# A change to a kernel

A Trainium2 kernel in Tile. Each change is traced through the code before it is run; then its result is given, and at the end why.

## The inputs

From the reference program:

~~~python
D_MODEL = 1024
BATCH = 1
SEQ = 256
DEPTH = 2
MEM_LEN = 256
D_RG = 1024
RG_BLOCKS = 4
RG_BLOCK = D_RG // RG_BLOCKS
RG_C = 8.0
CONV_W = 4
D_ML = 1024
ML_HEADS = 4
ML_HEAD_DIM = D_ML // ML_HEADS
ML_CHUNK = 128
D_XA = 1024
XA_HEADS = 4
XA_HEAD_DIM = D_XA // XA_HEADS
N_BRANCH = 3
N_IN = 2 * D_RG + 2 * D_ML + 2 * ML_HEADS + D_XA + N_BRANCH * D_MODEL
D_FF = 3584
N_EXPERTS = 8
TOP_K = 2
MOE_BLOCK = 128
N_DENSE = (DEPTH + 1) // 2
N_MOE = DEPTH // 2
EPS = 1e-6
kernel_name = "hybrid_rglru_mlstm_memxattn_moe"
~~~

The reference program's inputs, by name, type and shape:

~~~text
x: float32 [1, 256, 1024]
mem: float32 [1, 256, 1024]
norm_mix_g: float32 [2, 1024]
w_in: float32 [2, 1024, 8200]
conv_rg_w: float32 [2, 4, 1024]
conv_rg_b: float32 [2, 1024]
rg_w_a: float32 [2, 4, 256, 256]
rg_b_a: float32 [2, 1024]
rg_w_x: float32 [2, 4, 256, 256]
rg_b_x: float32 [2, 1024]
rg_lambda: float32 [2, 1024]
conv_ml_w: float32 [2, 4, 1024]
conv_ml_b: float32 [2, 1024]
ml_w_q: float32 [2, 4, 256, 256]
ml_w_k: float32 [2, 4, 256, 256]
ml_w_v: float32 [2, 4, 256, 256]
ml_b_i: float32 [2, 4]
ml_b_f: float32 [2, 4]
ml_norm_g: float32 [2, 1024]
mem_norm_g: float32 [2, 1024]
w_kv: float32 [2, 1024, 2048]
w_br_rg: float32 [2, 1024, 1024]
w_br_ml: float32 [2, 1024, 1024]
w_br_xa: float32 [2, 1024, 1024]
b_merge: float32 [2, 3072]
w_out: float32 [2, 1024, 1024]
norm_ffn_g: float32 [2, 1024]
ffn_w1: float32 [1, 1024, 3584]
ffn_w3: float32 [1, 1024, 3584]
ffn_w2: float32 [1, 3584, 1024]
router_w: float32 [1, 1024, 8]
router_b: float32 [1, 8]
moe_w1: float32 [1, 8, 1024, 3584]
moe_w3: float32 [1, 8, 1024, 3584]
moe_w2: float32 [1, 8, 3584, 1024]
final_norm_g: float32 [1024]
~~~

## The kernel

This version passes the check below. Parts that the changes do not touch are left out, as marked.

~~~python
from contextlib import ExitStack
import concourse.bass as bass
import concourse.tile as tile
from concourse import mybir
from concourse._compat import with_exitstack
F32 = mybir.dt.float32
F32R = mybir.dt.float32r
I32 = mybir.dt.int32
U32 = mybir.dt.uint32
AF = mybir.ActivationFunctionType
OP = mybir.AluOpType
AX = mybir.AxisListType
P = 128
T = 256
D = 1024
KB = D // P
L = 2
H = 4
HD = 256
FF = 3584
NF = FF // 512
NE = 8
EPS = 1e-6
BIG = 1.0e4
RAWS = 6
PARTS = 5
PAD = 128
WS_AT = (16, 48)
WM_AT = (0, 0)
EVERY = 3
AHEAD = ((1, 0, 0), (3, 0, 0), (1, 0, 1), (3, 0, 1), (2, 0, 0))
PER = 160
(V_NORM, V_RGW, V_RGB, V_BA, V_BX, V_LAM, V_MLW, V_MLB, V_MLG, V_MEMG, V_BM, V_FFN) = (
    0, 8, 40, 48, 56, 64, 72, 104, 112, 120, 128, 152)
V_FIN = L * PER
V_BI = V_FIN + 8
V_RB = V_BI + 8 * L
NV = V_RB + NE
C_ID, C_TS, C_TI, C_MB, C_IO = 0, 128, 256, 384, 512
NC_ = C_IO + T
S_Q, S_U, S_AX, S_AY, S_G, S_K, S_BR, S_OUT = 0, 2, 4, 6, 8, 14, 16, 22
@with_exitstack
def trunk(ctx, tc, xT, memT, vecs, consts, lin, linm, gif, bdw, rtw, f1, f3, f2, e1, e3, e2, out):
    nc = tc.nc
    cp = ctx.enter_context(tc.tile_pool(name="cp", bufs=1))
    up = ctx.enter_context(tc.tile_pool(name="up", bufs=10))
    wp = ctx.enter_context(tc.tile_pool(name="wp", bufs=2))
    gp = ctx.enter_context(tc.tile_pool(name="gp", bufs=2))
    sp = ctx.enter_context(tc.tile_pool(name="sp", bufs=2))
    pp = ctx.enter_context(tc.tile_pool(name="pp", bufs=4, space=bass.MemoryType.PSUM))
    seq = [0]
    st = None
    def nm(s):
        seq[0] += 1
        return f"{s}{seq[0]}"
    def view(t, shape, at):
        size = 1
        for n in shape[1:]:
            size *= n
        t = t[:, at:at + size]
        n = [0, 0] + list(shape[2:])
        if len(shape) == 3:
            return t.rearrange("p (a b) -> p a b", b=n[2])
        if len(shape) == 4:
            return t.rearrange("p (a c b) -> p a c b", c=n[2], b=n[3])
        return t
    def unit(dt=F32, shape=(P, KB, T), name="u"):
        return up.tile(list(shape), dt, tag="u", name=nm(name))
    def bank(tag="mm"):
        return pp.tile([P, 512], F32, tag=tag, name=nm(tag))
    def small(shape, tag, dt=F32, bufs=2):
        return sp.tile(list(shape), dt, tag=tag, name=nm(tag), bufs=bufs)
    def scr(shape, dt=F32):
        return small(shape, "t2", dt, bufs=3)
    act = nc.scalar.activation
    dve = nc.vector
    stt = nc.vector.scalar_tensor_tensor
    vec = cp.tile([P, NV], F32, name="vec")
    con = cp.tile([P, NC_], F32, name="con")
    x = cp.tile([P, KB, T], F32, name="x")
    ident = con[:, C_ID:C_ID + P]
    ones = cp.tile([P, P], F32, name="ones")
    def lcol(l, off, b):
        return vec[:, l * PER + off + b:l * PER + off + b + 1]
    def mm(o, lhsT, rhs, start, stop, **kw):
        nc.tensor.matmul(o, lhsT, rhs, start=start, stop=stop, **kw)
    def transpose(o, i):
        n = i.shape[0]
        nc.tensor.transpose(o, i, con[0:n, C_ID:C_ID + n])
    def passes(o, wh, wl, xh, xl, first, last, **kw):
        mm(o, wh, xh, first, False, **kw)
        mm(o, wh, xl, False, False, **kw)
        mm(o, wl, xh, False, last, **kw)
    def split(hi, lo, src):
        act(hi, src, AF.Copy)
        dve.tensor_sub(lo, src, hi.bitcast(F32))
    def wload(src):
        halves = []
        for hf in range(2):
            raw = wp.tile(list(src.shape)[1:], F32, tag="raw", name=nm("raw"), bufs=RAWS)
            nc.sync.dma_start(raw, src[hf])
            halves.append(raw)
        return halves
    def half(shape, tag, at):
        return view(wp.tile([P, 1024 + PAD], F32R, tag=tag, name=nm(tag), bufs=PARTS), shape, at)
    def wsplit(src, at):
        shape = list(src.shape)
        hi, lo = half(shape, "whi", at[0]), half(shape, "wlo", at[1])
        split(hi, lo, src)
        return hi, lo
    def gated(shape):
        return [gp.tile(list(shape), F32R, tag=tag, name=nm(tag), bufs=2) for tag in ("gh_", "gl_")]
    def ws_half(raw, xh, xl, ps):
        for h in range(2):
            wh, wl = wsplit(raw[:, h * 4:(h + 1) * 4], WS_AT)
            for j in range(2):
                for k in range(4):
                    kk = h * 4 + k
                    passes(ps[:, j * T:(j + 1) * T], wh[:, k, j * P:(j + 1) * P], wl[:, k, j * P:(j + 1) * P],
                           xh[:, kk], xl[:, kk], kk == 0 and j == 0, kk == KB - 1, skip_group_check=True)
    def ws_slab(src, xh, xl, done):
        raw = wload(src)
        for hf in range(2):
            ps = bank()
            ws_half(raw[hf], xh, xl, ps)
            done(hf * 2, ps)
    def wm_slab(src, xh, xl, done):
        raw = wload(src)
        pss = [bank(), bank()]
        for q in range(4):
            wh, wl = wsplit(raw[q // 2][:, (q % 2) * 2:(q % 2 + 1) * 2], WM_AT)
            for t in range(2):
                for k in range(2):
                    kk = q * 2 + k
                    passes(pss[t], xh[:, kk, t * P:(t + 1) * P], xl[:, kk, t * P:(t + 1) * P], wh[:, k], wl[:, k],
                           kk == 0, kk == KB - 1)
        for t in range(2):
            done(t, pss[t])
    def recip_sqrt(o, src, scale, shape):
        s = scr(shape)
        act(s, src, AF.Sqrt, bias=eps, scale=scale)
        dve.reciprocal(o, s)
    def rstd_of(src):
        sq = unit(name="sq")
        ps = bank("ax")
        for b in range(0, KB, 2):
            act(sq[:, b:b + 2], src[:, b:b + 2], AF.Square)
            dve.tensor_add(sq[:, b], sq[:, b], sq[:, b + 1])
            mm(ps[:, :T], ones, sq[:, b], b == 0, b == KB - 2)
        r = small((P, T), "rstd", bufs=1)
        recip_sqrt(r, ps[:, :T], 1.0 / D, (P, T))
        return r
    def norm_split(src, gcol):
        r = rstd_of(src)
        hi = unit(F32R, name="nh")
        lo = unit(F32R, name="nl")
        for b in range(KB):
            t = small((P, T), "nt", bufs=2)
            stt(t, src[:, b], gcol(b), r, op0=OP.mult, op1=OP.mult)
            split(hi[:, b], lo[:, b], t)
        return hi, lo
    def log1p(o, t, shape, tag):
# ... lines 163 to 170 left out
        for c in (15.0, 13.0, 11.0, 9.0, 7.0, 5.0, 3.0):
            stt(a, a, 1.0 / c, s2, op0=OP.add, op1=OP.mult)
        stt(o, a, 1.0, s, op0=OP.add, op1=OP.mult)
        dve.tensor_scalar_mul(o, o, 2.0)
    def mem_load(l):
        m = unit(name="mem")
        for b in range(0, KB, 4):
            nc.sync.dma_start(m[:, b:b + 4], memT[:, b:b + 4])
        return m
    def mem_split(l, m):
# ... lines 181 to 183 left out
        ps = bank("ax")
        for b in range(0, KB, 2):
            act(sq[:, b:b + 2], m[:, b:b + 2], AF.Square)
            for k in (b, b + 1):
                dve.tensor_scalar_mul(m[:, k], m[:, k], lcol(l, V_MEMG, k))
            split(mh[:, b:b + 2], ml[:, b:b + 2], m[:, b:b + 2])
            dve.tensor_add(sq[:, b], sq[:, b], sq[:, b + 1])
            mm(ps[:, :T], ones, sq[:, b], b == 0, b == KB - 2)
        r = small((P, T), "mrstd", bufs=1)
        recip_sqrt(r, ps[:, :T], 1.0 / D, (P, T))
        kT = unit(name="kT")
        v = unit(shape=(P, 2, D), name="v")
        rt = small((P, 2), "mrt", bufs=1)
        return mh, ml, r, rt, sq, kT, v
    def kv_slab(l, st, i):
        mh, ml, r, rt, sq, kT, v = st
        if i < 2:
            def done(b, ps):
                for j in range(2):
                    dve.tensor_mul(kT[:, i * 4 + b + j], ps[:, j * T:(j + 1) * T], r)
            ws_slab(lin[l, S_K + i], mh, ml, done)
            if i == 1:
                ps = bank("ax")
                for t in range(2):
                    for b in range(0, KB, 2):
                        mm(ps[:, t:t + 1], sq[:, b, t * P:(t + 1) * P], ones[:, 0:1], b == 0, b == KB - 2)
                recip_sqrt(rt, ps[:, 0:2], 1.0 / D, (P, 2))
        else:
            s = slice((i - 2) * 512, (i - 1) * 512)
            wm_slab(linm[l, i], mh, ml, lambda t, ps: act(v[:, t, s], ps, AF.Copy, scale=rt[:, t:t + 1]))
    def to_unit(dst, base):
        return lambda b, ps: act(dst[:, base + b:base + b + 2], ps.rearrange("p (b t) -> p b t", b=2), AF.Copy)
    def attention(l, kT, v, q, yh, yl):
        for h in range(H):
            ps = bank("ax")
# ... lines 219 to 221 left out
            ps3 = ps.rearrange("p (t m) -> p t m", t=2)
            mx = small((P, 2), "amx")
            dve.tensor_reduce(mx, ps3, op=OP.max, axis=AX.X)
            nb = small((P, 2), "anb")
            dve.tensor_scalar_mul(nb, mx, -1.0 / 16.0)
            p = scr((P, 2, T))
            sm = small((P, 2), "asm")
            for t in range(2):
                act(p[:, t], ps3[:, t], AF.Exp, bias=nb[:, t:t + 1], scale=1.0 / 16.0, accum_out=sm[:, t:t + 1])
            rs = small((P, 2), "ars")
            dve.reciprocal(rs, sm)
            for t in range(2):
                dve.tensor_scalar_mul(p[:, t], p[:, t], rs[:, t:t + 1])
            pt = bank("ax")
            for m in range(2):
                for t in range(2):
# ... lines 238 to 245 left out
    def conv(dst, src, l, wo, bo):
        for b in range(KB):
            act(dst[:, b], src[:, b], AF.Identity, bias=lcol(l, bo, b), scale=lcol(l, wo + 24, b))
            for k in (2, 1, 0):
                s = 3 - k
                stt(dst[:, b, s:], src[:, b, :T - s], lcol(l, wo + 8 * k, b), dst[:, b, s:], op0=OP.mult, op1=OP.add)
    def bd_load(i, l):
        raw = wp.tile([P, 4, 2, 256], F32, tag="raw", name=nm("raw"), bufs=RAWS)
        nc.sync.dma_start(raw, bdw[l, i])
        return raw
    def pair(src):
        hi, lo = gated((P, 2, T))
        split(hi, lo, src)
        return hi, lo
    def bd_cm(w, g, s):
        ps = bank("ax")
        for j in range(2):
            c = slice(j * P, (j + 1) * P)
            for ib in range(2):
                passes(ps[:, j * T:(j + 1) * T], w[0][:, g, ib, c], w[1][:, g, ib, c], s[0][:, ib], s[1][:, ib],
                       ib == 0, ib == 1)
        return ps
    def bd_tm(ps, w, g, s, t, j):
        tk = slice(t * P, (t + 1) * P)
        for ib in range(2):
            passes(ps[:, j * 256:(j + 1) * 256], s[0][:, ib, tk], s[1][:, ib, tk], w[0][:, g, ib], w[1][:, g, ib],
                   ib == 0, ib == 1)
    def rg_a(l):
        lam = vec[:, l * PER + V_LAM:l * PER + V_LAM + 8]
        n = small((P, 8), "lmn")
        t = small((P, 8), "lmt")
        o = small((P, 8), "lmo")
        stt(n, lam, -1.0, lam, op0=OP.mult, op1=OP.max)
        act(t, n, AF.Exp, scale=-1.0)
        log1p(o, t, (P, 8), "lp")
        dve.tensor_scalar(n, lam, -1.0, 0.0, op0=OP.mult, op1=OP.max)
        dve.tensor_add(o, o, n)
        dve.tensor_scalar_mul(o, o, 8.0)
        return o
    def rglru(l, ax):
# ... lines 286 to 303 left out
        act(a, r, AF.Exp, scale=-1.0)
# ... lines 305 to 313 left out
        return xc
    def rg_out(l, xc, ay, yh, yl):
        for s in (slice(0, 4), slice(4, 8)):
            dve.tensor_mul(xc[:, s], xc[:, s], ay[:, s])
            split(yh[:, s], yl[:, s], xc[:, s])
    def mlstm(l, u, zps, o, yh, yl):
# ... lines 320 to 330 left out
        act(t, n, AF.Exp, scale=-1.0)
        log1p(ls, t, (P, 2, H), "lz")
        stt(ls, zf, 0.0, ls, op0=OP.min, op1=OP.subtract)
# ... lines 334 to 345 left out
        M = small((4, 256), "zM", bufs=1)
# ... lines 347 to 354 left out
        pt = bank("ax")
# ... lines 356 to 361 left out
        act(em, em, AF.Exp, scale=-1.0)
# ... lines 363 to 409 left out
        WT = []
        pden = bank("ax")
        for c in range(2):
# ... lines 413 to 416 left out
            E = scr((P, H, P))
# ... lines 418 to 469 left out
        for b in range(0, KB, 2):
# ... lines 471 to 474 left out
            for j in range(2):
                g = lcol(l, V_MLG, b + j)
                act(yh[:, b + j], ps[:, j * T:(j + 1) * T], AF.Copy, scale=g)
                stt(yl[:, b + j], ps[:, j * T:(j + 1) * T], g, yh[:, b + j].bitcast(F32), op0=OP.mult, op1=OP.subtract)
    def merge(l, br, hh, hl, yh, yl, mg, first):
        for s in range(2):
            rg = wload(lin[l, S_G + 2 * br + s])
            rb = wload(lin[l, S_BR + 2 * br + s])
            for hf in range(2):
                b = s * 4 + hf * 2
                pg = bank()
                ws_half(rg[hf], hh, hl, pg)
                sg = scr((P, 2, T))
                for j in range(2):
                    act(sg[:, j], pg[:, j * T:(j + 1) * T], AF.Sigmoid, bias=lcol(l, V_BM + 8 * br, b + j))
                pb = bank()
                ws_half(rb[hf], yh, yl, pb)
                pb3 = pb.rearrange("p (b t) -> p b t", b=2)
                if first:
                    dve.tensor_mul(mg[:, b:b + 2], sg, pb3)
                else:
                    dve.tensor_mul(sg, sg, pb3)
                    dve.tensor_add(mg[:, b:b + 2], mg[:, b:b + 2], sg)
    def mixer(l, kv, hh, hl, before, after):
        u = unit(name="mu")
        for s in range(2):
            ws_slab(lin[l, S_U + s], hh, hl, to_unit(u, 4 * s))
        gw = small((P, KB, 8), "gw", bufs=1)
        nc.scalar.dma_start(gw, gif[l])
        gh = half((P, KB, P), "whi", WS_AT[0])
        gl = half((P, KB, P), "wlo", WS_AT[1])
        nc.gpsimd.memset(gh.bitcast(F32), 0.0)
        nc.gpsimd.memset(gl.bitcast(F32), 0.0)
        split(gh[:, :, 0:8], gl[:, :, 0:8], gw)
        zps = bank("ax")
        for k in range(KB):
            passes(zps[:, :T], gh[:, k], gl[:, k], hh[:, k], hl[:, k], k == 0, k == KB - 1)
        zT = small((8, T), "zrw", bufs=1)
        dve.tensor_copy(zT, zps[0:8, :T])
# ... lines 514 to 517 left out
        for s in range(2):
            ws_slab(lin[l, S_Q + s], hh, hl, to_unit(q, 4 * s))
        xh = unit(F32R, name="xah")
        xl = unit(F32R, name="xal")
        attention(l, kv[0], kv[1], q, xh, xl)
        o = unit(shape=(P, 2, D), name="o")
        for s in range(2):
            wm_slab(linm[l, s], hh, hl, lambda t, ps: act(o[:, t, s * 512:(s + 1) * 512], ps, AF.Sigmoid))
        mh = unit(F32R, name="mlh")
        ml = unit(F32R, name="mll")
        mlstm(l, u, zps, o, mh, ml)
        ax = unit(name="ax")
        for s in range(2):
            ws_slab(lin[l, S_AX + s], hh, hl, to_unit(ax, 4 * s))
        xc = rglru(l, ax)
        ay = unit(name="ay")
        for s in range(2):
            ws_slab(lin[l, S_AY + s], hh, hl, lambda b, ps: act(
                ay[:, s * 4 + b:s * 4 + b + 2], ps.rearrange("p (b t) -> p b t", b=2), AF.Gelu_apprx_tanh))
        mg = unit(name="mg")
        merge(l, 2, hh, hl, xh, xl, mg, True)
        rh = unit(F32R, name="rgh")
        rl = unit(F32R, name="rgl")
        rg_out(l, xc, ay, rh, rl)
        merge(l, 1, hh, hl, mh, ml, mg, False)
        merge(l, 0, hh, hl, rh, rl, mg, False)
        if l == 0:
            nonlocal st
# ... lines 546 to 548 left out
        for b in range(0, KB, 2):
            split(gh_[:, b:b + 2], gl_[:, b:b + 2], mg[:, b:b + 2])
        before(mg)
        raws = [wload(lin[l, S_OUT + s]) for s in range(2)]
        for b in range(0, KB, 2):
            ps = bank()
# ... lines 555 to 557 left out
    def ffn(l, hh, hl):
        ys = [bank("ax") for _ in range(4)]
        def second(c, gs):
            raw = wload(f2[c])
            for j in range(4):
                wh, wl = wsplit(raw[j // 2][:, j % 2], WS_AT)
                gh, gl = gs[j // 2]
                for d in range(KB):
                    o = ys[d // 2][:, (d % 2) * T:(d % 2 + 1) * T]
                    passes(o, wh[:, d * P:(d + 1) * P], wl[:, d * P:(d + 1) * P], gh[:, j % 2], gl[:, j % 2],
                           c == 0 and j == 0 and d % 2 == 0, c == NF - 1 and j == 3, skip_group_check=True)
        pend = None
        for c in range(NF):
            r1 = wload(f1[c])
            r3 = wload(f3[c])
            gs = []
            for hf in range(2):
                p1 = bank()
                ws_half(r1[hf], hh, hl, p1)
                s1 = scr((P, 512))
                act(s1, p1, AF.Silu)
                p3 = bank()
                ws_half(r3[hf], hh, hl, p3)
                dve.tensor_mul(s1, s1, p3)
                gh, gl = gated((P, 2, T))
                split(gh, gl, s1.rearrange("p (b t) -> p b t", b=2))
                gs.append((gh, gl))
            if pend is not None:
                second(*pend)
            pend = (c, gs)
        second(*pend)
        for d in range(0, KB, 2):
            dve.tensor_add(x[:, d:d + 2], x[:, d:d + 2], ys[d // 2].rearrange("p (b t) -> p b t", b=2))
    def moe_in(l):
        rw = small((P, KB, NE), "gw", bufs=1)
        nc.scalar.dma_start(rw, rtw)
        for b in range(KB):
            dve.tensor_scalar_mul(rw[:, b], rw[:, b], lcol(l, V_FFN, b))
# ... lines 596 to 598 left out
        def after(b0):
            for b in (b0, b0 + 1):
                for t in range(2):
                    tk = slice(t * P, (t + 1) * P)
                    transpose(xt[t][b // 4][:, (b % 4) * P:(b % 4 + 1) * P], x[:, b, tk])
                    mm(pl[:, t * NE:(t + 1) * NE], x[:, b, tk], rw[:, b], b == 0 and t == 0, b == KB - 1,
                       skip_group_check=True)
            if b0 % 4 == 2:
                for t in range(2):
                    jk = scr((P, 512))
                    act(jk, xt[t][b0 // 4], AF.Square, accum_out=ss[:, t, b0 // 4:b0 // 4 + 1])
        return pl, xt, ss, after
    def moe(l, pl, xt, ss):
        count = [0]
        ahead = {}
        comb = []
        def eload(w, e, c, every):
            if (w, e, c) in ahead:
                return ahead.pop((w, e, c))
            src = (e1, e2, e3)[w - 1][e, c]
            halves = []
            for hf in range(2):
                count[0] += 1
                shape = list(src.shape)[1:]
                if count[0] % every == 0:
                    raw = unit(shape=shape, name="rawu")
                else:
                    raw = wp.tile(shape, F32, tag="raw", name=nm("raw"), bufs=RAWS)
                nc.sync.dma_start(raw, src[hf])
                halves.append(raw)
            return halves
        for key in AHEAD:
            ahead[key] = eload(*key, 2)
        dve.tensor_add(ss[:, :, 0], ss[:, :, 0], ss[:, :, 1])
        r = small((P, 2), "mr", bufs=1)
        recip_sqrt(r, ss[:, :, 0], 1.0 / D, (P, 2))
        lg = small((P, 2, NE), "lg", bufs=1)
        v8 = small((P, 2, 8), "v8", bufs=1)
        i8 = small((P, 2, 8), "i8", U32, bufs=1)
        fi = small((P, 2, 8), "fi", bufs=1)
        rb = vec[:, V_RB:V_RB + NE]
        for t in range(2):
            stt(lg[:, t], pl[:, t * NE:(t + 1) * NE], r[:, t:t + 1], rb, op0=OP.mult, op1=OP.add)
            dve.max(v8[:, t], lg[:, t])
            dve.max_index(i8[:, t], v8[:, t], lg[:, t])
        dve.tensor_copy(fi, i8)
        mask = small((P, 2, NE), "mk", bufs=1)
        ge = small((P, 2, NE), "ge", bufs=1)
        o1 = small((P, 2, NE), "o1", bufs=1)
        io = con[:, C_IO:C_IO + NE]
        for t in range(2):
            dve.tensor_scalar(mask[:, t], io, fi[:, t, 0:1], None, op0=OP.is_equal)
            dve.tensor_scalar(o1[:, t], io, fi[:, t, 1:2], None, op0=OP.is_equal)
        dve.tensor_add(mask, mask, o1)
        pc = bank()
        ts_ = con[:, C_TS:C_TS + P]
        mm(pc[:, 0:16], ts_, mask.rearrange("p t e -> p (t e)"), True, False, skip_group_check=True)
        mm(pc[:, 8:16], ones, mask[:, 0], False, True, skip_group_check=True)
        pm = small((P, 2, NE), "pm", bufs=1)
        stt(pm, pc[:, 0:16].rearrange("p (t e) -> p t e", t=2), 1.0, mask, op0=OP.add, op1=OP.mult)
        dve.tensor_scalar_add(pm, pm, -1.0)
        hth = unit(F32R, (P, 2, D), "hth")
        htl = unit(F32R, (P, 2, D), "htl")
        for t in range(2):
            for g in range(2):
                o = slice(g * 512, (g + 1) * 512)
                act(hth[:, t, o], xt[t][g], AF.Copy, scale=r[:, t:t + 1])
                stt(htl[:, t, o], xt[t][g], r[:, t:t + 1], hth[:, t, o].bitcast(F32), op0=OP.mult, op1=OP.subtract)
        gt = small((P, 2, 2), "gt", bufs=1)
        gd = small((P, 2, 1), "gd", bufs=1)
# ... lines 669 to 673 left out
        for t in range(2):
            dve.tensor_sub(ge[:, t], mask[:, t], o1[:, t])
            dve.tensor_scalar_mul(ge[:, t], ge[:, t], gt[:, t, 0:1])
            stt(ge[:, t], o1[:, t], gt[:, t, 1:2], ge[:, t], op0=OP.mult, op1=OP.add)
        def select(sel, e, t, base):
            dve.tensor_scalar(sel, con[:, C_IO + base:C_IO + base + P], pm[:, t, e:e + 1], None, op0=OP.is_equal)
        def counts():
            pc = bank()
            for t in range(2):
                mm(pc[:, 0:8], ones, mask[:, t], t == 0, t == 1)
            cnt = small((P, 16), "cnt", bufs=1)
            cnti = small((P, 16), "cnti", I32, bufs=1)
            dve.tensor_copy(cnt[:, 0:8], pc[:, 0:8])
            dve.tensor_reduce(cnt[:, 8:9], cnt[:, 0:8], op=OP.max, axis=AX.X)
            dve.tensor_copy(cnti[:, 0:9], cnt[:, 0:9])
            return cnti
        def gather(pr):
            sel = scr((P, 2, 2, P), F32R)
            for t in range(2):
                for j in range(2):
                    select(sel[:, t, j], 2 * pr + j, t, 0)
            xh = unit(F32R, (P, KB, 256), "Xh")
            xl = unit(F32R, (P, KB, 256), "Xl")
            for b in range(0, KB, 2):
                ps = bank()
                for j in range(2):
                    o = ps[:, j * 256:(j + 1) * 256]
                    for n, src in enumerate((hth, htl)):
                        for t in range(2):
                            mm(o, src[:, t, (b + j) * P:(b + j + 1) * P], sel[:, t].rearrange("p e c -> p (e c)"),
                               n == 0 and t == 0, n == 1 and t == 1)
                for j in range(2):
                    o = ps[:, j * 256:(j + 1) * 256]
                    g = lcol(l, V_FFN, b + j)
                    act(xh[:, b + j], o, AF.Copy, scale=g)
                    stt(xl[:, b + j], o, g, xh[:, b + j].bitcast(F32), op0=OP.mult, op1=OP.subtract)
            return xh, xl, sel
        def scatter(pr, sel):
            sT = small((P, 2, T), "selT", F32R, bufs=1)
            gs = small((P, 2), "gs")
            ps = bank()
            pg = bank()
            for j in range(2):
                for t in range(2):
                    transpose(ps[:, j * T + t * P:j * T + (t + 1) * P], sel[:, t, j].bitcast(F32))
                for t in range(2):
                    mm(pg[:, j:j + 1], sel[:, t, j].bitcast(F32), ge[:, t, 2 * pr + j:2 * pr + j + 1], t == 0, t == 1)
            act(sT, ps.rearrange("p (e t) -> p e t", e=2), AF.Copy)
            dve.tensor_copy(gs, pg[:, 0:2])
            return sT, gs
        def wm(raw, xh, xl, cs, ps):
            for q in range(4):
                wh, wl = wsplit(raw[q // 2][:, (q % 2) * 2:(q % 2 + 1) * 2], WM_AT)
                for k in range(2):
                    kk = q * 2 + k
                    passes(ps, xh[:, kk, cs], xl[:, kk, cs], wh[:, k], wl[:, k], kk == 0, kk == KB - 1)
        def second(e, c, gT, ys, sc):
            raw = eload(2, e, c, EVERY)
            gh, gl = gT
            for j in range(4):
                wh, wl = wsplit(raw[j // 2][:, j % 2], WM_AT)
                for n in range(2):
                    passes(ys[n], gh[:, j], gl[:, j], wh[:, n * 512:(n + 1) * 512], wl[:, n * 512:(n + 1) * 512],
                           c == 0 and j == 0, c == NF - 1 and j == 3)
            if c == NF - 1:
                comb.append((e, ys, sc))
        def combine(e, ys, sc):
            sT, gs = sc
            yu = unit(F32R, (P, 2, 2, 512))
            yh, yl = yu[:, 0], yu[:, 1]
            for n in range(2):
                yg = scr((P, 512))
                dve.tensor_scalar_mul(yg, ys[n], gs[:, e % 2:e % 2 + 1])
                split(yh[:, n], yl[:, n], yg)
            for d in range(0, KB, 2):
                ps = bank()
                for j in range(2):
                    n, q = divmod(d + j, 4)
                    o = ps[:, j * T:(j + 1) * T]
                    mm(o, yl[:, n, q * P:(q + 1) * P], sT[:, e % 2], True, False)
                    mm(o, yh[:, n, q * P:(q + 1) * P], sT[:, e % 2], False, True)
                dve.tensor_add(x[:, d:d + 2], x[:, d:d + 2], ps.rearrange("p (b t) -> p b t", b=2))
        pend = sc = None
        X = gather(0)
        for e in range(NE):
            if e % 2 == 0 and e:
                X = Xn
            xh, xl, sel = X
            cs = slice((e % 2) * P, (e % 2 + 1) * P)
            ys = None
            for c in range(NF):
                r1 = eload(1, e, c, EVERY)
                r3 = eload(3, e, c, EVERY)
                p1 = bank()
                wm(r1, xh, xl, cs, p1)
                s1 = scr((P, 512))
                act(s1, p1, AF.Silu)
                p3 = bank()
                wm(r3, xh, xl, cs, p3)
                dve.tensor_mul(s1, s1, p3)
                if pend is not None:
                    second(*pend)
                if c == 1 and comb:
                    combine(*comb.pop())
                if c == 0:
                    ys = [bank("ax"), bank("ax")]
                if c == 2 and e % 2 == 0:
                    sc = scatter(e // 2, sel)
                if c == 4 and e % 2 == 1 and e < NE - 1:
                    Xn = gather(e // 2 + 1)
                if c == 2 and e == 0:
                    cnti = counts()
                pt = bank()
                for j in range(4):
                    transpose(pt[:, j * P:(j + 1) * P], s1[:, j * P:(j + 1) * P])
                gh, gl = gated((P, 4, P))
                split(gh, gl, pt.rearrange("p (j c) -> p j c", j=4))
                pend = (e, c, (gh, gl), ys, sc)
        second(*pend)
        combine(*comb.pop())
        def overflow(e):
            s2 = scr((P, 2, P), F32R)
            for t in range(2):
                select(s2[:, t], e, t, P)
            x2 = unit(shape=(P, KB, P))
            for b in range(0, KB, 4):
                ps = bank("ax")
                for j in range(4):
                    o = ps[:, j * P:(j + 1) * P]
                    for n, src in enumerate((hth, htl)):
                        for t in range(2):
                            mm(o, src[:, t, (b + j) * P:(b + j + 1) * P], s2[:, t], n == 0 and t == 0, n == 1 and t == 1)
                for j in range(4):
                    dve.tensor_scalar_mul(x2[:, b + j], ps[:, j * P:(j + 1) * P], lcol(l, V_FFN, b + j))
            s2T = scr((P, T))
            ps = bank("ax")
            for t in range(2):
                transpose(ps[:, t * P:(t + 1) * P], s2[:, t].bitcast(F32))
            for t in range(2):
                mm(ps[:, T:T + 1], s2[:, t].bitcast(F32), ge[:, t, e:e + 1], t == 0, t == 1)
            g2 = small((P, 1), "g2", bufs=1)
            dve.tensor_copy(s2T, ps[:, 0:T])
            dve.tensor_copy(g2, ps[:, T:T + 1])
            ys = [bank("ax"), bank("ax")]
            for c in range(NF):
                r1 = wload(e1[e, c])
                r3 = wload(e3[e, c])
                r2 = wload(e2[e, c])
                p1 = bank()
                p3 = bank()
                for raw, o in ((r1, p1), (r3, p3)):
                    for k in range(KB):
                        mm(o, x2[:, k], raw[k // 4][:, k % 4], k == 0, k == KB - 1)
                s1 = scr((P, 512))
                act(s1, p1, AF.Silu)
                dve.tensor_mul(s1, s1, p3)
                pt = bank()
                for j in range(4):
                    transpose(pt[:, j * P:(j + 1) * P], s1[:, j * P:(j + 1) * P])
                gT = scr((P, 4, P))
                dve.tensor_copy(gT, pt.rearrange("p (j c) -> p j c", j=4))
                for j in range(4):
                    for n in range(2):
                        mm(ys[n], gT[:, j], r2[j // 2][:, j % 2, n * 512:(n + 1) * 512], c == 0 and j == 0, c == NF - 1 and j == 3)
            yo = unit(shape=(P, D))
            for n in range(2):
                dve.tensor_scalar_mul(yo[:, n * 512:(n + 1) * 512], ys[n], g2)
            for d in range(0, KB, 2):
                ps = bank()
                for j in range(2):
                    mm(ps[:, j * T:(j + 1) * T], yo[:, (d + j) * P:(d + j + 1) * P], s2T, True, True)
                dve.tensor_add(x[:, d:d + 2], x[:, d:d + 2], ps.rearrange("p (b t) -> p b t", b=2))
        mx = nc.values_load(cnti[0:1, 8:9], min_val=0, max_val=T)
        with tc.If(mx > P):
            for e in range(NE):
                ce = nc.values_load(cnti[0:1, e:e + 1], min_val=0, max_val=T)
                with tc.If(ce > P):
                    overflow(e)
    eps = sp.tile([P, PAD], F32, name="eps", tag="eps", bufs=1)[:, 0:1]
    dve.memset(eps, EPS)
    dve.memset(ones, 1.0)
    nc.sync.dma_start(vec, vecs)
    m = mem_load(0)
    st = mem_split(0, m)
    kv_slab(0, st, 0)
    nc.sync.dma_start(x, xT)
    nc.sync.dma_start(con, consts)
    hh, hl = norm_split(x, lambda b: lcol(0, V_NORM, b))
    for i in range(1, 4):
        kv_slab(0, st, i)
    kv = st[5:]
    for l in range(L):
        if l == 1:
            hh, hl = norm_split(x, lambda b: lcol(l, V_NORM, b))
            kv_slab(1, st, 2)
            kv_slab(1, st, 3)
        if l == 0:
            mixer(l, kv, hh, hl, lambda mg: None, lambda b: None)
        else:
            hold = []
            def before(mg):
                warm = small((P, 2), "warm", bufs=1)
                act(warm, mg[:, 0, 0:2], AF.Sqrt, bias=eps, scale=0.0)
                hold.extend(moe_in(1))
            mixer(l, kv, hh, hl, before, lambda b: hold[3](b))
        if l == 0:
            hh, hl = norm_split(x, lambda b: lcol(0, V_FFN, b))
            kv_slab(1, st, 0)
            kv_slab(1, st, 1)
            ffn(0, hh, hl)
            kv = st[5:]
        else:
            moe(1, *hold[:3])
    y = unit(name="y")
    r = rstd_of(x)
    for b in range(KB):
        stt(y[:, b], x[:, b], vec[:, V_FIN + b:V_FIN + b + 1], r, op0=OP.mult, op1=OP.mult)
        if b % 2:
            (nc.sync if b % 4 == 1 else nc.scalar).dma_start(out[:, b - 1:b + 1], y[:, b - 1:b + 1])
_SHAPE = (1, T, D)
def _lay(inputs):
    import numpy as np
    a = {k: np.asarray(v) for k, v in inputs.items()}
    f = np.float32
    def cm(m):
        return np.ascontiguousarray(m.T.reshape(KB, P, -1).transpose(1, 0, 2))
    def cols(v):
        return v.reshape(-1, P).T
    def ws(w):
        n = w.shape[1] // 512
        return w.reshape(KB, P, n, 2, 256).transpose(2, 3, 1, 0, 4)
    def wm(w):
        n = w.shape[1] // 512
        return w.reshape(2, 4, P, n, 512).transpose(3, 0, 2, 1, 4)
    def wd(w):
        n = w.shape[0] // 512
        return w.reshape(n, 2, 2, P, D).transpose(0, 1, 3, 2, 4)
    vs = []
    for l in range(L):
        for k in ("norm_mix_g", "conv_rg_w", "conv_rg_b", "rg_b_a", "rg_b_x", "rg_lambda", "conv_ml_w", "conv_ml_b",
                  "ml_norm_g", "mem_norm_g", "b_merge", "norm_ffn_g"):
            vs.append(cols(a[k][l].reshape(-1)))
    vs.append(cols(a["final_norm_g"]))
    rows = [x for l in range(L) for x in (a["ml_b_i"][l], a["ml_b_f"][l])] + [a["router_b"][0]]
    vs.append(np.broadcast_to(np.concatenate(rows)[None], (P, 8 * L + NE)))
    vecs = np.ascontiguousarray(np.concatenate(vs, 1))
    i = np.arange(P)
    consts = np.concatenate([
        np.eye(P, dtype=f), (i[:, None] < i[None]).astype(f), (i[:, None] <= i[None]).astype(f),
        np.where(i[:, None] <= i[None], 0.0, BIG).astype(f), np.broadcast_to(np.arange(T, dtype=f)[None], (P, T))], 1)
    lin, linm, gif, bdw = [], [], [], []
    for l in range(L):
        w, kv = a["w_in"][l], a["w_kv"][l]
        lin.append(np.concatenate([ws(m) for m in (
            w[:, 4104:5128], w[:, 2048:3072], w[:, 0:1024], w[:, 1024:2048], w[:, 5128:8200], kv[:, :D],
            a["w_br_rg"][l], a["w_br_ml"][l], a["w_br_xa"][l], a["w_out"][l])], 0))
        linm.append(np.concatenate([wm(w[:, 3072:4096]), wm(kv[:, D:])], 0))
        gif.append(w[:, 4096:4104].reshape(KB, P, 8).transpose(1, 0, 2))
        bdw.append(np.stack([a[k][l].reshape(4, 2, P, 256).transpose(2, 0, 1, 3) for k in (
            "rg_w_a", "rg_w_x", "ml_w_q", "ml_w_k", "ml_w_v")]))
    c = np.ascontiguousarray
    return {
        "xT": cm(a["x"][0]), "memT": cm(a["mem"][0]), "vecs": vecs, "consts": c(consts), "lin": np.stack(lin),
        "linm": np.stack(linm), "gif": np.stack(gif), "bdw": np.stack(bdw),
        "rtw": c(a["router_w"][0].reshape(KB, P, NE).transpose(1, 0, 2)),
        "f1": c(ws(a["ffn_w1"][0])), "f3": c(ws(a["ffn_w3"][0])), "f2": c(wd(a["ffn_w2"][0])),
        "e1": np.stack([wm(m) for m in a["moe_w1"][0]]), "e3": np.stack([wm(m) for m in a["moe_w3"][0]]),
        "e2": np.stack([wd(m) for m in a["moe_w2"][0]]),
    }
def kernel(**inputs):
    import numpy as np
    import concourse.bacc as bacc
    from concourse.bass_utils import run_bass_kernel_spmd
    arrays = _lay(inputs)
    nc = bacc.Bacc("TRN2", target_bir_lowering=False, num_devices=1, dynamic_dma_scratch_size=8192)
    args = [nc.dram_tensor(k, v.shape, mybir.dt.from_np(v.dtype), kind="ExternalInput").ap() for k, v in arrays.items()]
    args.append(nc.dram_tensor("out", (P, KB, T), F32, kind="ExternalOutput").ap())
    with tile.TileContext(nc) as tc:
        trunk(tc, *args)
    r = run_bass_kernel_spmd(nc, [arrays], core_ids=[0])
    y = np.asarray(r.results[0]["out"])
    return np.ascontiguousarray(y.transpose(1, 0, 2).reshape(D, T).T).reshape(_SHAPE)
~~~

## The check

Each version is built for the chip and then run in the instruction-level simulator with its race detector on. The run must end, and the outputs must be finite and agree with the reference within bounds. A version can fail by a data race, a semaphore race, a deadlock, NaN or inf, wrong values, a read of memory that it has not written, or a refusal by the build. The simulator fills memory that was never written with NaN and refuses most reads of bytes that still belong to an earlier tile. Tile gives a tile its slot at its first write; tiles of one tag take their slots in the order in which the code first writes them, while other ready work may be reordered; a deadlock over slots is found when the kernel is built.

## Change 1, to the kernel above

~~~diff
--- before.py
+++ after.py
@@ -40,7 +40,7 @@
 NC_ = C_IO + T
 S_Q, S_U, S_AX, S_AY, S_G, S_K, S_BR, S_OUT = 0, 2, 4, 6, 8, 14, 16, 22
 @with_exitstack
-def trunk(ctx, tc, xT, memT, vecs, consts, lin, linm, gif, bdw, rtw, f1, f3, f2, e1, e3, e2, out):
+def trunk(ctx, tc, xT, memT, vecs, consts, lin, linm, gif, bdw, rtw, f1, f3, f2, e1, e3, e2, fing, out):
     nc = tc.nc
     cp = ctx.enter_context(tc.tile_pool(name="cp", bufs=1))
     up = ctx.enter_context(tc.tile_pool(name="up", bufs=10))
@@ -80,6 +80,7 @@
     x = cp.tile([P, KB, T], F32, name="x")
     ident = con[:, C_ID:C_ID + P]
     ones = cp.tile([P, P], F32, name="ones")
+    gfin = cp.tile([P, D], F32, name="gfin")
     def lcol(l, off, b):
         return vec[:, l * PER + off + b:l * PER + off + b + 1]
     def mm(o, lhsT, rhs, start, stop, **kw):
@@ -629,6 +630,7 @@
             return halves
         for key in AHEAD:
             ahead[key] = eload(*key, 2)
+        nc.scalar.dma_start(gfin, fing)
         dve.tensor_add(ss[:, :, 0], ss[:, :, 0], ss[:, :, 1])
         r = small((P, 2), "mr", bufs=1)
         recip_sqrt(r, ss[:, :, 0], 1.0 / D, (P, 2))
@@ -737,14 +739,17 @@
                            c == 0 and j == 0, c == NF - 1 and j == 3)
             if c == NF - 1:
                 comb.append((e, ys, sc))
+        def gated_split(e, ys, gs):
+            yu = unit(F32R, (P, 2, 2, 512))
+            yh, yl = yu[:, 0], yu[:, 1]
+            g = gs[:, e % 2:e % 2 + 1]
+            for n in range(2):
+                act(yh[:, n], ys[n], AF.Copy, scale=g)
+                stt(yl[:, n], ys[n], g, yh[:, n].bitcast(F32), op0=OP.mult, op1=OP.subtract)
+            return yh, yl
         def combine(e, ys, sc):
             sT, gs = sc
-            yu = unit(F32R, (P, 2, 2, 512))
-            yh, yl = yu[:, 0], yu[:, 1]
-            for n in range(2):
-                yg = scr((P, 512))
-                dve.tensor_scalar_mul(yg, ys[n], gs[:, e % 2:e % 2 + 1])
-                split(yh[:, n], yl[:, n], yg)
+            yh, yl = gated_split(e, ys, gs)
             for d in range(0, KB, 2):
                 ps = bank()
                 for j in range(2):
@@ -753,44 +758,31 @@
                     mm(o, yl[:, n, q * P:(q + 1) * P], sT[:, e % 2], True, False)
                     mm(o, yh[:, n, q * P:(q + 1) * P], sT[:, e % 2], False, True)
                 dve.tensor_add(x[:, d:d + 2], x[:, d:d + 2], ps.rearrange("p (b t) -> p b t", b=2))
-        pend = sc = None
-        X = gather(0)
-        for e in range(NE):
-            if e % 2 == 0 and e:
-                X = Xn
-            xh, xl, sel = X
-            cs = slice((e % 2) * P, (e % 2 + 1) * P)
-            ys = None
-            for c in range(NF):
-                r1 = eload(1, e, c, EVERY)
-                r3 = eload(3, e, c, EVERY)
-                p1 = bank()
-                wm(r1, xh, xl, cs, p1)
-                s1 = scr((P, 512))
-                act(s1, p1, AF.Silu)
-                p3 = bank()
-                wm(r3, xh, xl, cs, p3)
-                dve.tensor_mul(s1, s1, p3)
-                if pend is not None:
-                    second(*pend)
-                if c == 1 and comb:
-                    combine(*comb.pop())
-                if c == 0:
-                    ys = [bank("ax"), bank("ax")]
-                if c == 2 and e % 2 == 0:
-                    sc = scatter(e // 2, sel)
-                if c == 4 and e % 2 == 1 and e < NE - 1:
-                    Xn = gather(e // 2 + 1)
-                if c == 2 and e == 0:
-                    cnti = counts()
-                pt = bank()
-                for j in range(4):
-                    transpose(pt[:, j * P:(j + 1) * P], s1[:, j * P:(j + 1) * P])
-                gh, gl = gated((P, 4, P))
-                split(gh, gl, pt.rearrange("p (j c) -> p j c", j=4))
-                pend = (e, c, (gh, gl), ys, sc)
-        second(*pend)
-        combine(*comb.pop())
+        def tokens(t, tag):
+            accs = [bank(tag), bank(tag)]
+            for b in range(KB):
+                transpose(accs[b // 4][:, (b % 4) * P:(b % 4 + 1) * P], x[:, b, t * P:(t + 1) * P])
+            return accs
+        def last(e, ys, sc, accs):
+            sT, gs = sc
+            yh, yl = gated_split(e, ys, gs)
+            fs = small((P, 2, 2), "mss", bufs=1)
+            for n in range(2):
+                for y in (yh, yl):
+                    for t in range(2):
+                        mm(accs[t][n], sT[:, e % 2, t * P:(t + 1) * P], y[:, n], False, y is yl, skip_group_check=True)
+                for t in range(2):
+                    jk = scr((P, 512))
+                    act(jk, accs[t][n], AF.Square, accum_out=fs[:, t, n:n + 1])
+            y = unit(shape=(P, 2, D), name="y")
+            for t in range(2):
+                fr = small((P, 1), "fr")
+                dve.tensor_add(fr, fs[:, t, 0:1], fs[:, t, 1:2])
+                recip_sqrt(fr, fr, 1.0 / D, (P, 1))
+                for n in range(2):
+                    o = slice(n * 512, (n + 1) * 512)
+                    stt(y[:, t, o], accs[t][n], fr, gfin[:, o], op0=OP.mult, op1=OP.mult)
+                    (nc.sync if n == 0 else nc.scalar).dma_start(out[t, :, o], y[:, t, o])
         def overflow(e):
             s2 = scr((P, 2, P), F32R)
             for t in range(2):
@@ -843,12 +835,57 @@
                 for j in range(2):
                     mm(ps[:, j * T:(j + 1) * T], yo[:, (d + j) * P:(d + j + 1) * P], s2T, True, True)
                 dve.tensor_add(x[:, d:d + 2], x[:, d:d + 2], ps.rearrange("p (b t) -> p b t", b=2))
-        mx = nc.values_load(cnti[0:1, 8:9], min_val=0, max_val=T)
-        with tc.If(mx > P):
-            for e in range(NE):
-                ce = nc.values_load(cnti[0:1, e:e + 1], min_val=0, max_val=T)
-                with tc.If(ce > P):
-                    overflow(e)
+        def rest():
+            mx = nc.values_load(cnti[0:1, 8:9], min_val=0, max_val=T)
+            with tc.If(mx > P):
+                for e in range(NE):
+                    ce = nc.values_load(cnti[0:1, e:e + 1], min_val=0, max_val=T)
+                    with tc.If(ce > P):
+                        overflow(e)
+        pend = sc = None
+        X = gather(0)
+        for e in range(NE):
+            if e % 2 == 0 and e:
+                X = Xn
+            xh, xl, sel = X
+            cs = slice((e % 2) * P, (e % 2 + 1) * P)
+            ys = None
+            if e == NE - 1:
+                rest()
+            for c in range(NF):
+                r1 = eload(1, e, c, EVERY)
+                r3 = eload(3, e, c, EVERY)
+                p1 = bank()
+                wm(r1, xh, xl, cs, p1)
+                s1 = scr((P, 512))
+                act(s1, p1, AF.Silu)
+                p3 = bank()
+                wm(r3, xh, xl, cs, p3)
+                dve.tensor_mul(s1, s1, p3)
+                if pend is not None:
+                    second(*pend)
+                if c == 1 and comb:
+                    combine(*comb.pop())
+                if c == 0:
+                    ys = [bank("ax"), bank("ax")]
+                if c == 2 and e % 2 == 0:
+                    sc = scatter(e // 2, sel)
+                if c == 4 and e % 2 == 1 and e < NE - 1:
+                    Xn = gather(e // 2 + 1)
+                if c == 2 and e == 0:
+                    cnti = counts()
+                pt = bank()
+                for j in range(4):
+                    transpose(pt[:, j * P:(j + 1) * P], s1[:, j * P:(j + 1) * P])
+                gh, gl = gated((P, 4, P))
+                split(gh, gl, pt.rearrange("p (j c) -> p j c", j=4))
+                pend = (e, c, (gh, gl), ys, sc)
+                if e == NE - 1 and c == 4:
+                    early = tokens(0, "ax")
+        warm = small((P, 2), "warm", bufs=1)
+        act(warm, s1[:, 0:2], AF.Sqrt, bias=eps, scale=0.0)
+        second(*pend)
+        last(*comb.pop(), (early, tokens(1, "mm")))
     eps = sp.tile([P, PAD], F32, name="eps", tag="eps", bufs=1)[:, 0:1]
     dve.memset(eps, EPS)
     dve.memset(ones, 1.0)
@@ -884,12 +921,6 @@
             kv = st[5:]
         else:
             moe(1, *hold[:3])
-    y = unit(name="y")
-    r = rstd_of(x)
-    for b in range(KB):
-        stt(y[:, b], x[:, b], vec[:, V_FIN + b:V_FIN + b + 1], r, op0=OP.mult, op1=OP.mult)
-        if b % 2:
-            (nc.sync if b % 4 == 1 else nc.scalar).dma_start(out[:, b - 1:b + 1], y[:, b - 1:b + 1])
 _SHAPE = (1, T, D)
 def _lay(inputs):
     import numpy as np
@@ -939,17 +970,18 @@
         "f1": c(ws(a["ffn_w1"][0])), "f3": c(ws(a["ffn_w3"][0])), "f2": c(wd(a["ffn_w2"][0])),
         "e1": np.stack([wm(m) for m in a["moe_w1"][0]]), "e3": np.stack([wm(m) for m in a["moe_w3"][0]]),
         "e2": np.stack([wd(m) for m in a["moe_w2"][0]]),
+        "fing": c(np.broadcast_to(a["final_norm_g"][None], (P, D))),
     }
 def kernel(**inputs):
     import numpy as np
     import concourse.bacc as bacc
     from concourse.bass_utils import run_bass_kernel_spmd
     arrays = _lay(inputs)
-    nc = bacc.Bacc("TRN2", target_bir_lowering=False, num_devices=1, dynamic_dma_scratch_size=8192)
+    nc = bacc.Bacc("TRN2", target_bir_lowering=False, num_devices=1, dynamic_dma_scratch_size=2048)
     args = [nc.dram_tensor(k, v.shape, mybir.dt.from_np(v.dtype), kind="ExternalInput").ap() for k, v in arrays.items()]
-    args.append(nc.dram_tensor("out", (P, KB, T), F32, kind="ExternalOutput").ap())
+    args.append(nc.dram_tensor("out", (2, P, D), F32, kind="ExternalOutput").ap())
     with tile.TileContext(nc) as tc:
         trunk(tc, *args)
     r = run_bass_kernel_spmd(nc, [arrays], core_ids=[0])
     y = np.asarray(r.results[0]["out"])
-    return np.ascontiguousarray(y.transpose(1, 0, 2).reshape(D, T).T).reshape(_SHAPE)
+    return y.reshape(_SHAPE)
~~~

### Trace

1. Hunks in diff order.
- `trunk` gains the argument `fing`, placed before `out`.
- `gfin`, [P, 1024] F32, joins pool `cp`: 4096 bytes per partition.
- `nc.scalar.dma_start(gfin, fing)` runs in `moe`, after the `AHEAD` loads.
- `gated_split` replaces the `yg`/`split` body of `combine`. It reads PSUM `ys` twice, and no `t2` tile is used.
- The expert loop moves below `overflow`. `tokens` (two banks of a given tag) and `last` (tags `mss`, `fr`, `t2`, `u`) are new.
- `rest()` wraps the overflow test and runs at the start of e = 7. `tokens(0, "ax")` runs at e = 7, c = 4.
- After the loop come `warm`, `second`, `tokens(1, "mm")` and `last`.
- The channel-major final norm in `trunk` is removed. `out` becomes (2, P, D), `_lay` gains `fing`, and the scratch size falls from 8192 to 2048.

2. Arguments. `_lay` ends with `e1, e3, e2, fing`, then `out` is appended. The signature reads `e1, e3, e2, fing, out`, so the binding is right. `fing` is the gain broadcast to (128, 1024), which matches `gfin`. Its first read is the last `stt`, and its only writer is the DMA, which Tile orders before that read.

3. Space. Growth is 4096 for `gfin` and 4 bytes twice for `fr`, each padded. Even at 128 bytes per slot that is 4096 + 256 = 4352. The scratch gives back 8192 - 2048 = 6144, so the net is smaller. No printed DMA is issued from the Pool queue (only `memset` runs there), so the smaller descriptor scratch has no visible user. `warm` has the same shape and tag as in `before`.

4. `gated_split` legality. `act(yh[:, n], ys[n], AF.Copy, scale=g)` reads one PSUM tensor and writes SBUF. The `stt` has `ys[n]` in PSUM, `g` as a pointer scalar and `yh` in SBUF, so one PSUM tensor input. The pair computes hi = round(g·ys), lo = g·ys - hi, as `gather` does.

5. Is `rest()` safe in the middle of the loop? At the start of e = 7 the pending item is (6, 6): `gh, gl`, `ys` (two `ax` banks), `sT, gs`. Its `eload` has not happened, and `ahead` emptied at e = 0, so all six `raw` slots can serve the three `wload`s of an overflow trip. `overflow` takes `ax` banks for `ps` (released by copies), then two for its own `ys`: 2 + 2 = 4. In `t2`, `s2T`, `s1` and `gT` make three once `s2` is finished, and the pair-3 `sel` was consumed by `scatter` at e = 6, c = 2. `mm` needs `p1`, `p3`, `pt` from four. In tag `u`, `hth, htl, xh, xl` are live with `x2` and `yo` added. The slots suffice. `cnti` is assigned at e = 0, c = 2, before the closure runs.

6. Is `x` complete when `tokens(0, "ax")` reads it? `combine` for e = 6 pops at e = 7, c = 1, and overflow additions precede e = 7. At c = 4 only expert 7's contribution is missing, and `last` is meant to add it in PSUM. Tile orders the transposes after the `tensor_add` writes to `x`.

7. Banks at the end. `ys` of e = 7 holds two `ax` banks from c = 1, and `early` takes the other two at c = 4; no later `ax` request appears. `tokens(1, "mm")` takes two of four `mm` banks after the last `pt` is split. No cycle of slots appears.

8. `last`, shapes. For each n, y and t: `mm(accs[t][n], sT[:, e % 2, t * P:(t + 1) * P], y[:, n], False, ...)`. The stationary operand is [128 slots, 128 tokens] F32R, the moving operand [128 slots, 512] F32R, the output [128 tokens, 512]. Since `accs[b // 4]` holds d blocks 4n to 4n+3, columns match. e % 2 = 1 matches `gs[:, 1:2]`. Indices are right.

9. `last`, accumulation. Every matmul here passes start = False, so each element adds or overwrites by its written bit. What leaves the bits? `tokens` fills a bank with four transposes: `transpose(accs[b // 4][:, (b % 4) * P:(b % 4 + 1) * P], x[:, b, ...])`, through `nc.tensor.transpose(o, i, con[...])` with no flag passed. The Trainium skill (PSUM page) describes packed transposes as four in one bank, all with flag 0x1, fine because nothing accumulates, and states that a first-flag write clears bits for the entire 2 KiB bank across the quadrants written, not only its own columns. The question is whether that packing survives a later accumulation.

10. By hand for bank `accs[0]` with first-flag transposes.
- b = 0: all bits cleared; columns 0-127 written, bits set (an fp32 transpose does set them).
- b = 1: all bits cleared; bits set on 128-255 only. Data in 0-127 stays.
- b = 2: bits on 256-383 only.
- b = 3: bits on 384-511 only.

The first `yh` matmul then covers columns 0-511 with start = False. Columns 384-511 add to x. Columns 0-383 have clear bits, so the product overwrites x and sets the bits. The `yl` matmul then adds everywhere. The bank ends with x + y in the last 128 columns and y alone in the other 384. The same holds for all four `accs` banks.

11. Could the transpose be issued without the first flag? The wrapper passes no start argument, and the default lies in the builder. If it were unflagged, transposes into a recycled bank whose bits were set by earlier matmuls would add onto old data unless transposes never accumulate. The existing uses rely on overwriting into recycled banks: `pt = bank()` with four transposes per c, after that slot held `p1`, whose bits are set on all 512 columns. So an unflagged, accumulating transpose would already spoil the base version. What remains is a flagged transpose, or a special form that overwrites without clearing other columns. The Trainium skill describes only the clearing form, and for narrow elements says it clears whatever its flag.

12. Contrast in the same file: `ws_half` starts only at `kk == 0 and j == 0`, precisely because a second start clears the other half. `tokens` has no such care, and `skip_group_check=True` in `last` silences the group check on this pattern.

13. Size of the error. For tokens outside expert 7, y is zero, so three of four blocks of the output become 0 times a reciprocal root of the surviving sum. `eps` and the surviving quarter keep the root finite, so no NaN follows. The output is finite and far off.

14. Remaining pieces. `recip_sqrt(fr, fr, ...)` reads `fr` through ScalarE into `s` and then writes `fr`, ordered by Tile. The final `stt` has one PSUM tensor input, a pointer scalar and SBUF `gfin`. `out[t, :, o]` tiles (2, P, D) exactly, and `y.reshape(_SHAPE)` gives (1, 256, 1024) in token order. The `warm` activation reads the last `s1` with scale 0.0, which is harmless.

15. Weighing. The left-out lines of attention, log1p, mem_split, mlstm and rglru do not touch this path. Space, slots and ordering close. The accumulation over four packed transposes does not: it loses the residual in 384 of every 512 columns on every schedule, if `nc.tensor.transpose` carries the first flag, as step 11 makes likely. The forecast is wrong finite values; the remaining doubt is the builder's transpose flag.

Verdict before the run: it gives wrong values (chance of passing: 23 in 100).

### Result

The version deadlocked.

~~~text
DeadlockException: Deadlock detected!
Tile u3320_19051 (needed by I-19032, BassTileConditionalBlock from kernel.py::840) is waiting for a slot of tag 'u' of pool 'up' (bufs=10); only 4 of that tag's slots are held (by Xh2975_17596, Xl2976_17597, hth1480_11417, htl1481_11418), but this control-flow block can't start until as many are free as its body uses.
If the tiles on a line above must be live at the same time, raise bufs= for their tag or give some of them another tag.
  line 983, in kernel: with tile.TileContext(nc) as tc:
~~~

## Trying a fix

The message: the conditional block needs slots of `u` for u3320, and cannot start while Xh2975, Xl2976, hth1480 and htl1481 hold 4 of 10. So 6 free are too few. By the name counter, u3320 is `x2` of `overflow(0)`. The overflow test formerly followed the last `combine`, with the pair's X tiles dead. The new `rest()` at e = 7 precedes readers of `xh, xl`, which therefore cannot be released; the last two `ax` banks of expert 6 straddle it too. The block must sit where only `hth, htl` survive. The start of e = 6 supplies this, once expert 5 is flushed and `gather(3)` follows the block; before the loop, `ahead` tiles would straddle it. Separately, step 10's bit clearing is mended: identity matmuls with one start per bank seed `accs`.

~~~diff
--- before.py
+++ after.py
@@ -762,5 +762,6 @@
             accs = [bank(tag), bank(tag)]
             for b in range(KB):
-                transpose(accs[b // 4][:, (b % 4) * P:(b % 4 + 1) * P], x[:, b, t * P:(t + 1) * P])
+                mm(accs[b // 4][:, (b % 4) * P:(b % 4 + 1) * P], x[:, b, t * P:(t + 1) * P], ident,
+                   b % 4 == 0, False, skip_group_check=True)
             return accs
         def last(e, ys, sc, accs):
@@ -846,4 +847,10 @@
         X = gather(0)
         for e in range(NE):
+            if e == NE - 2:
+                second(*pend)
+                combine(*comb.pop())
+                pend = None
+                rest()
+                Xn = gather(e // 2)
             if e % 2 == 0 and e:
                 X = Xn
@@ -851,6 +858,4 @@
             cs = slice((e % 2) * P, (e % 2 + 1) * P)
             ys = None
-            if e == NE - 1:
-                rest()
             for c in range(NF):
                 r1 = eload(1, e, c, EVERY)
@@ -871,5 +876,5 @@
                 if c == 2 and e % 2 == 0:
                     sc = scatter(e // 2, sel)
-                if c == 4 and e % 2 == 1 and e < NE - 1:
+                if c == 4 and e % 2 == 1 and e < NE - 3:
                     Xn = gather(e // 2 + 1)
                 if c == 2 and e == 0:
~~~

At the new place only `hth, htl` hold slots of `u`, leaving 8 free, and `ax`, `mm`, `raw` and `t2` carry nothing across, as in the passing version. Expert 5 is combined once and pair 3 is gathered once. The seeding matmuls leave every column's written bit set, so the expert product adds to x. No tile is added. Doubt remains over the exact slot demand of the block and the space total, which the deadlock may have hidden. Chance of passing: 80 in 100.

The patched version passed the check.

The run confirms the two repairs together: the build completes and the outputs agree; the version was not run on a chip. It cures the deadlock. The seeding by `mm(..., ident, ...)` was not tested alone, so step 10's clearing is not proven. The patch gives up two overlaps at e = 6: expert 5's last `second` and `combine` no longer sit inside expert 6's work, and `gather(3)` no longer runs ahead at e = 5.

## Why change 1 failed

As the message puts it, this control-flow block can't start until as many slots of tag `u` are free as its body uses. The `If` unrolls `overflow(e)` eight times, each with an `x2` and a `yo`, 16 `u` tiles in all. How many slots are reserved for them is not printed. Six free were too few, and the base kernel built with at most eight free, so a need of seven or eight is inferred. Before the change, the block stood after the last use of the pair's tiles.

On a chip. The build stops while the instructions are being ordered, so no program exists and nothing reaches a chip.

The trace in hindsight. Step 5 visited the right place and closed it wrongly: "In tag `u`, `hth, htl, xh, xl` are live with `x2` and `yo` added. The slots suffice." It took the two tiles of one overflow trip as the need. The printed loop `for e in range(NE)` puts eight trips in one `If`, which Tile schedules as a discrete unit. The base kernel's position after the loop would have shown which two tiles had become live across the block. Step 5 counted `raw`, `ax`, `t2` and `mm` by one trip as well; the message names only `u`, so those counts were not tested. Step 15's "Space, slots and ordering close" inherits the error for slots.

The forecast of wrong values rested on steps 9 to 13, the `tokens` transposes clearing each other's bits. The build stopped before that could show. The patched version replaces those transposes by identity matmuls with one start per bank, so its pass neither proves nor refutes the suspicion. The pass does bear out the space total of step 3.

To carry over. When a change moves a Tile `If` block, list the tiles that are written before its new place and still used after it, and do not take one trip of its body as the need: the block waits for its whole need at once, and only the free slots at a place where it is known to build are shown to be enough.
